# A change to a kernel

A Trainium2 kernel in Tile. Each change is traced through the code before it is run; then its result is given, and at the end why.

## The inputs

From the reference program:

~~~python
D_MODEL = 1024
BATCH = 1
SEQ = 512
DEPTH = 2
HEAD_DIM = 64
N_HEADS = D_MODEL // HEAD_DIM
SB_HEADS = N_HEADS // 2
NSA_HEADS = N_HEADS - SB_HEADS
NSA_KV_GROUPS = 2
FOX_HEADS = N_HEADS
CMP_LEN = 32
CMP_STRIDE = 16
SEL_LEN = 64
SEL_TOP = 16
WINDOW = 512
N_BRANCH = 3
Q_BLOCK = 128
ROPE_THETA = 500000.0
ROT_DIM = HEAD_DIM // 4
D_FF = 256 * ((8 * D_MODEL // 3 + 255) // 256)
CONV_WIDTH = 3
NORM_EPS = 1e-6
N_EVEN = (DEPTH + 1) // 2
N_ODD = DEPTH // 2
SB_W = SB_HEADS * HEAD_DIM
NSA_QW = NSA_HEADS * HEAD_DIM
NSA_KVW = NSA_KV_GROUPS * HEAD_DIM
EVEN_SPLITS = (SB_W, SB_W, SB_W, NSA_QW) + (NSA_KVW,) * 6 + (NSA_HEADS * N_BRANCH,)
EVEN_IN = sum(EVEN_SPLITS)
FOX_W = FOX_HEADS * HEAD_DIM
ODD_SPLITS = (FOX_W, FOX_W, FOX_W, FOX_HEADS)
ODD_IN = sum(ODD_SPLITS)
kernel_name = 'hybrid_stickbreak_nsa_fox_convffn'
_drawn_inputs = setup_inputs
def setup_inputs(seed: int = 0) -> dict:
    key = jax.random.key(seed)
    k = jax.random.split(key, 17)
    def nrm(kk, shape, scale):
        return jax.random.normal(kk, shape, jnp.float32) * scale
    d = D_MODEL
    lc = CMP_LEN * HEAD_DIM
    return {
        'x': nrm(k[0], (BATCH, SEQ, d), 1.0),
        'attn_norm': 1.0 + nrm(k[1], (DEPTH, d), 0.02),
        'ffn_norm': 1.0 + nrm(k[2], (DEPTH, d), 0.02),
        'ev_w_in': nrm(k[3], (N_EVEN, d, EVEN_IN), d ** -0.5),
        'ev_cmp_pos_k': nrm(k[4], (N_EVEN, CMP_LEN, HEAD_DIM), 0.2),
        'ev_cmp_pos_v': nrm(k[5], (N_EVEN, CMP_LEN, HEAD_DIM), 0.2),
        'ev_cmp_w_k': nrm(k[6], (N_EVEN, lc, HEAD_DIM), lc ** -0.5),
        'ev_cmp_w_v': nrm(k[7], (N_EVEN, lc, HEAD_DIM), lc ** -0.5),
        'ev_w_out': nrm(k[8], (N_EVEN, SB_W + NSA_QW, d), (SB_W + NSA_QW) ** -0.5),
        'od_w_in': nrm(k[9], (N_ODD, d, ODD_IN), d ** -0.5),
        'od_b_f': 2.0 + nrm(k[10], (N_ODD, FOX_HEADS), 0.5),
        'od_w_out': nrm(k[11], (N_ODD, FOX_W, d), FOX_W ** -0.5),
        'ffn_w_in': nrm(k[12], (DEPTH, d, 2 * D_FF), d ** -0.5),
        'ffn_conv_w': nrm(k[13], (DEPTH, CONV_WIDTH, D_FF), CONV_WIDTH ** -0.5),
        'ffn_conv_b': nrm(k[14], (DEPTH, D_FF), 0.02),
        'ffn_w_out': nrm(k[15], (DEPTH, D_FF, d), D_FF ** -0.5),
        'final_norm': 1.0 + nrm(k[16], (d,), 0.02),
    }
def setup_inputs(seed=0):
    import zlib
    import numpy as np
    out = dict(_drawn_inputs(seed))
    spreads = {}
    factors = {'attn_norm': 3.165,
     'ffn_norm': 2.782,
     'ev_cmp_pos_k': 8.0,
     'ffn_conv_b': 4.187,
     'final_norm': 2.864}
    for name, (base, spread) in spreads.items():
        noise = np.random.default_rng([zlib.crc32(name.encode()), seed]).standard_normal(out[name].shape)
        drawn = base * np.exp(spread * noise) if base else spread * noise
        out[name] = jnp.asarray(drawn.astype(out[name].dtype))
    for name, factor in factors.items():
        out[name] = (out[name] * factor).astype(out[name].dtype)
    return out
~~~

## The kernel

This version passes the check below. Parts that the changes do not touch are left out, as marked.

~~~python
from collections import deque
from contextlib import ExitStack
import numpy as np
import concourse.bass as bass
import concourse.tile as tile
from concourse import mybir
from concourse._compat import with_exitstack
F32 = mybir.dt.float32
F32R = mybir.dt.float32r
BF = mybir.dt.bfloat16
AF = mybir.ActivationFunctionType
ALU = mybir.AluOpType
AX = mybir.AxisListType
PSUM = bass.MemoryType.PSUM
P = 128
SEQ = 512
D = 1024
NK = D // P
NF = 22
NB = SEQ // P
NEG = -1.0e30
EPS = 1e-6
POFF = ({0: 0, 1: 512, 3: 896, 2: 1024}, {2: 1280, 0: 1536, 1: 2048, 3: 2432})
TGRP = (((0, 0),), ((0, 1), (0, 3)), ((0, 2), (1, 2)), ((1, 0),), ((1, 1), (1, 3)))
EOFF = [256, 0, 384, 768]
# ... lines 26 to 33 stand in the diff
    def add(self, *gens):
        self.q.extend([g, False] for g in gens)
    def _start(self, n):
        for it in self.q[:n]:
            if not it[1]:
                it[1] = True
                next(it[0])
    def step(self, n):
        while n > 0 and self.q:
            self._start(2)
# ... lines 44 to 49 left out
    def all(self):
        while self.q:
            self.step(1)
    def get(self, d, key):
        while key not in d:
            self.step(1)
        return d[key]
class Ordered:
    def __init__(self, tc, engine, on, dma=False):
        self.tc, self.engine, self.on, self.dma = tc, engine, on, dma
# ... lines 60 to 72 left out
        self.prio, self.take, self.give, self.lat = prio, take, give, lat
# ... lines 74 to 80 left out
class Plan:
    LAG = 0.08
    def __init__(self, begin, wait, **bufs):
        self.bufs = {n: [(0.0, i) for i in range(b)] for n, b in bufs.items()}
# ... lines 85 to 88 left out
    def add(self, eng, cost, fn, *deps, prio=5.0, take=(), give=(), lat=0.0):
        j = Job(eng, cost, fn, [d for d in deps if d is not None], prio, take, give, lat)
        self.jobs.append(j)
        return j
    def _when(self, j):
        t = self.free[j.eng]
        for d in j.deps:
            if d.end is None:
                return None
            if d.eng != j.eng:
                t = max(t, d.end + (0.25 if d.eng == "PE" else self.LAG))
# ... lines 100 to 107 left out
    def run(self):
        while self.jobs:
            best = None
            ready = {}
            for j in self.jobs:
                t = self._when(j)
                if t is not None:
                    ready.setdefault(j.eng, []).append((t, j))
            assert ready, "the plan is stuck"
            for r in ready.values():
                t0 = min(t for t, _ in r)
                t, j = min((x for x in r if x[0] <= t0 + self.wait.get(x[1].eng, 0.03)), key=lambda x: x[1].prio)
                if best is None or t < best[0]:
# ... lines 121 to 129 left out
            for n in j.give:
                for n, i in [(n, 0)] if isinstance(n, str) else [g for g in n.got if g[0] == "b"]:
                    self.bufs[n].append((j.end + (0.17 if j.eng == "PE" else 0.0), i))
# ... lines 133 to 135 left out
def trunk(ctx, tc, A):
    nc = tc.nc
    inorder = [False]
    pe, act, dve, pool, sp = [Ordered(tc, e, inorder, e is nc.sync)
# ... lines 140 to 143 left out
    wp = EP(tc.tile_pool(name="wp", bufs=2))
    pp = EP(tc.tile_pool(name="pp", bufs=2, space=PSUM))
    def mm(out, l, r, st, sp_, on=False):
        pe.matmul(out, l, r, start=st, stop=sp_, skip_group_check=on)
    def bank(n, name):
        return pp.tile([P, SEQ], F32, tag=f"b{n}", bufs=1, name=name)
    turns = deque((0, 1))
    names = dict(t=2, o=3)
    def mm_bank():
        turns.rotate(-1)
        return bank(turns[-1], "mm")
# ... lines 155 to 160 left out
        return pp.tile([P, 2, SEQ], F32, tag="s", bufs=2, name="s")
    def s_bank():
        return s_banks()[:, 0]
    def table(last=None):
        if last is None:
# ... lines 166 to 169 left out
    X, XX = [], []
    def load_x(c, ahead=None):
        t = xp.tile([P, 2, SEQ], F32, tag=f"x{c // 2}", name=f"x{c // 2}")
        XX[c // 2:] = [t]
        for h in range(2):
            if ahead:
                ahead[h]()
            sp.dma_start(t[:, h], A["x"][c + h])
            X[c + h:] = [t[:, h]]
# ... lines 179 to 190 left out
    def load_consts(pool0):
        mz.append(pool0.tile([P, SEQ], F32, name="mz"))
        for t, n in ((ones, "ones"), (ident, "ident"), (mz[0], "mz"), (mk, "mk"), (conv, "conv")):
            sp.dma_start(t, A[n])
    def warm():
        z = wp.tile([P, SEQ], BF, tag="sq", bufs=2, name="zero")
        pool.memset(z, 0.0)
        ps = bank(names["t"], "t")
# ... lines 199 to 202 left out
        return [wp.tile(wide, F32R, tag=t, bufs=2, name=t)[:, :, 0:shape[2]] for t in ("whi", "wlo")]
    fed = [None]
    def weights(src, shape, alloc=None, behind=None):
        w = wp.tile(shape, F32, tag="wraw", bufs=2, name="wraw")
        h, l = alloc(shape) if alloc is not None else weight_parts(shape)
        sp.dma_start(w, src)
        with ExitStack() as es:
            if behind is not None:
                es.enter_context(tc.issue_after(behind))
            act.copy(h, w)
            dve.tensor_sub(l, w, h.bitcast(F32))
        return h, l
    def unit(src, use, ps=None, hl=None):
        h, l = weights(src, [P, NK, P]) if hl is None else hl
        yield
        ps = mm_bank() if ps is None else ps()
        for k in range(NK):
# ... lines 220 to 222 left out
            if k == NK - 1:
                use(ps)
            yield
    def vgroup(srcs, n, use, allocs=(None, None)):
        ws = [weights(s, [P, NK // 2, n], a) for s, a in zip(srcs, allocs)]
        yield
        for tb in range(NB):
            t = slice(tb * P, tb * P + P)
            ps = mm_bank()
            for k in range(NK):
# ... lines 233 to 237 left out
                if k == NK - 1:
                    use(tb, ps)
# ... lines 240 to 242 left out
    def squares(c, eng=pool):
        sq = wp.tile([P, SEQ], F32, tag="sq", bufs=2, name="sq")
        act.activation(sq, X[c], AF.Square)
        if c == 0:
            ACC[0] = cp.tile([P, SEQ], F32, tag="acc", name="acc")
            eng.tensor_copy(ACC[0], sq)
        else:
            eng.tensor_add(ACC[0], ACC[0], sq)
# ... lines 251 to 253 left out
    def scale_x(c, layer):
# ... lines 255 to 257 left out
        act.activation(XH[c], X[c], AF.Copy, scale=g)
        dve.scalar_tensor_tensor(XL[c], X[c], g, XH[c].bitcast(F32), op0=ALU.mult, op1=ALU.subtract)
# ... lines 260 to 262 left out
    def inv_sqrt(r, ss, n):
        t = wp.tile([P, SEQ], F32, tag="sq", bufs=2, name="rs_t")
        u = wp.tile([P, SEQ], F32, tag="sq", bufs=2, name="rs_u")
# ... lines 266 to 272 left out
    def acc_parts():
        return [wp.tile([P, SEQ], F32R, tag="sq", bufs=2, name=n) for n in ("acch", "accl")]
# ... lines 275 to 279 left out
    def norm_stats():
        h, l = acc_parts()
        act.copy(h, ACC[0])
        acc_low(h, l)
        ps = s_bank()
        ones_sum(ps, h, l)
        inv_sqrt(rstd, ps, SEQ)
        d = wp.tile([P, NB, P], F32, tag="sq", bufs=2, name="diag")
        dve.tensor_mul(d, rstd.rearrange("p (b q) -> p b q", b=NB), ident.unsqueeze(1).to_broadcast([P, NB, P]))
        dve.tensor_reduce(rtok, d, axis=AX.X, op=ALU.add)
# ... lines 290 to 296 left out
    def put_v(vt, h0, nh, tb, ps, c0):
        src = ps[:, c0:c0 + nh * 64].rearrange("p (h d) -> p h d", d=64)
# ... lines 299 to 301 left out
    class Mixer:
# ... lines 303 to 309 left out
        def weights(self, src, shape, place=None, token="w", split=None):
            box, n, self.seq = {}, shape[1] * shape[2], self.seq + 1
            p = 1.2 + 0.001 * self.seq
            def load():
                box["w"] = wp.tile(shape, F32, tag="wraw", bufs=2, name="wraw")
                w = box["w"] if split is None else box["w"].rearrange("p (m k) c -> p m k c", k=split)
                sp.dma_start(w, src)
            def hi():
                box["h"], box["l"] = place(shape) if place else weight_parts(shape)
                act.copy(box["h"], box["w"])
            a = self.plan.add("SP", 0.35, load, self.prev_load, prio=p, take=("wraw",), lat=3.3)
            b = self.plan.add("ACT", 0.19 + 0.00085 * n, hi, a, prio=p, take=(token,))
            c = self.plan.add("DVE", 0.16 + 0.00104 * n, lambda: dve.tensor_sub(box["l"], box["w"], box["h"].bitcast(F32)),
                              b, prio=p, give=("wraw",))
            self.prev_load = a
            return box, c
        def dense(self, w, k0, n, mv, after=(), end=True):
            box, j = {}, None
            for k in range(n):
                def step(k=k):
# ... lines 330 to 335 left out
                j = self.plan.add("PE", 0.69, step, w[1], j, *(after if k == 0 else ()), prio=100 + self.seq,
# ... lines 337 to 341 left out
        def evac(self, bj, scale, tag, bufs, token=None, own=None):
            b, j = bj
            box = {}
            def fn():
                box["f"] = evac(own or self.qp, b["ps"], scale, tag, bufs)
            return box, self.plan.add("DVE", 0.69, fn, j, prio=1, give=(b["job"],), take=(token,) if token else ())
        def halves(self, bj, scale, tag, bufs):
            box, j = self.evac(bj, scale, "sq", 2, "sq", wp)
            def hi():
                box["h"], box["l"] = [self.qp.tile([P, SEQ], F32R, tag=t, bufs=bufs, name=t) for t in (tag + "h", tag)]
                act.copy(box["h"], box["f"])
            j = self.plan.add("ACT", 0.62, hi, j, prio=1.1, take=(tag,))
            return box, self.plan.add("DVE", 0.69, lambda: dve.tensor_sub(box["l"], box["f"], box["h"].bitcast(F32)), j, prio=1.1, give=("sq",))
        def split(self, fj, hi_, lo_, take=(), give=()):
            box, j = fj
            def hi():
                box["h"], box["l"] = [self.qp.tile([P, SEQ], F32R, tag=t, bufs=n, name=t) for t, n in (hi_, lo_)]
                act.copy(box["h"], box["f"])
            j = self.plan.add("ACT", 0.62, hi, j, prio=1.1, take=take)
            j = self.plan.add("DVE", 0.69, lambda: dve.tensor_sub(box["l"], box["f"], box["h"].bitcast(F32)), j, prio=1.1, give=give)
            return box, j
        def values(self, srcs, n, places, out, more=None):
            ws = [self.weights(a, [P, NK // 2, n], *p) for a, p in zip(srcs, places)]
            last, j = None, None
            for tb in range(NB):
                t = slice(tb * P, tb * P + P)
                box = {}
                for k in range(0, NK, 2):
                    def step(k=k, t=t, box=box):
# ... lines 371 to 387 left out
        def project(self, A_wo, ms, a, n, OH, OL, after, use=None):
# ... lines 389 to 393 left out
                j = self.plan.add("DVE", 0.69, lambda m=m, b=b: dve.tensor_add(X[m], X[m], b["ps"]), j, prio=1, give=(b["job"],))
                if use is not None:
                    use(m, j)
        def feed(self, m, layer, j):
            g = ng[:, layer, m:m + 1]
            box = {}
            def square():
                box["sq"] = wp.tile([P, SEQ], F32, tag="sq", bufs=2, name="sq")
# ... lines 402 to 404 left out
            def add():
                if m == 0:
                    pool.tensor_copy(ACC[0], box["sq"])
                else:
                    fed[0] = (dve if m == NK - 1 else pool).tensor_add(ACC[0], ACC[0], box["sq"]).ins
# ... lines 410 to 419 left out
        def pair(self, n, q, k, vt, vh, done=None, sb=False, bias=None, gate=None, gj=None, cmp=None, o=None, first=True, last=True,
# ... lines 421 to 424 left out
            sj = []
# ... lines 426 to 466 left out
                    j = plan.add("DVE", d, lambda lv=lv, ii=ii, w2=w2: dve.scalar_tensor_tensor(
                        lv(), B["s", ii][:, :, 0:w2], 0.0, lv(), op0=ALU.max, op1=ALU.add), j, prio=2 + u)
# ... lines 469 to 477 left out
                    j = plan.add("DVE", d, lambda ii=ii, w2=w2, ev=ev: dve.tensor_sub(ev(), B["s", ii][:, :, 0:w2], ev()), j,
                                 prio=2 + u, give=("s",))
# ... lines 480 to 561 left out
            own = ("b",) if cmp or (first and not head) else ()
            if tie and first:
                own = ("b", "b")
# ... lines 565 to 581 left out
            return plan.add("DVE", 0.7, lambda: dve.tensor_sub(ob["l"], B["o"], ob["h"].bitcast(F32)), a, prio=1, give=(oj,))
# ... lines 583 to 611 left out
        def cmp_transpose(self, c, ready, u):
# ... lines 613 to 617 left out
            def hi():
                c["pc"] = self.ap.tile([P, SEQ], F32R, tag="pc", bufs=1, name="pc")
                act.copy(c["pc"][0:64], c["pt"][0:64])
            t = j = plan.add("PE", 0.45, T, ready, prio=21 + u, take=("b", "pc"), give=("cs",))
            j = plan.add("ACT", 0.6, hi, j, prio=1)
            return plan.add("DVE", 0.7, lambda: dve.tensor_sub(c["pc"][64:128], c["pt"][0:64], c["pc"][0:64].bitcast(F32)), j,
                            prio=1, give=(t,))
    def proj(m, srcs, o, use=None):
# ... lines 626 to 629 left out
        ps = mm_bank()
        k = 0
        for (h, l), kn in ws:
            for kk in range(kn):
# ... lines 634 to 637 left out
                if k == n:
                    dve.tensor_add(X[m], X[m], ps)
                    if use is not None:
                        use(m)
                yield
    def layer0():
        with ExitStack() as es:
            qp = es.enter_context(tc.tile_pool(name="qp0", bufs=2))
            c0 = es.enter_context(tc.tile_pool(name="c0", bufs=1))
            ap = es.enter_context(tc.tile_pool(name="ap0", bufs=2))
            sm = SM[0] = es.enter_context(tc.tile_pool(name="sm0", bufs=1))
            rc = c0.tile([P, SEQ], F32, tag="rc", name="rc")
            rs = c0.tile([P, SEQ], F32, tag="rs", name="rs")
            OH = [c0.tile([P, SEQ], F32R, name=f"oh{c}") for c in range(4)]
            OL = [c0.tile([P, SEQ], F32R, name=f"ol{c}") for c in range(4)]
# ... lines 653 to 662 left out
            def rope(f):
                s = ap.tile([P, SEQ], F32, tag="swp", bufs=1, name="swp")
                pool.memset(s, 0.0)
                for b in (0, 64):
                    sp.dma_start(s[b:b + 8], f[b + 8:b + 16])
                    sp.dma_start(s[b + 8:b + 16], f[b:b + 8])
# ... lines 669 to 671 left out
            def q_use(key, rp):
                def use(ps):
# ... lines 674 to 677 left out
                return use
            def k_use(key, rp, tag="k"):
                def use(ps):
# ... lines 681 to 684 left out
                return use
            def v_use(key):
                def use(tb, ps):
# ... lines 688 to 697 left out
                return use
# ... lines 699 to 719 left out
            raw = [wp.tile([P, NK, P], F32, tag="wraw", bufs=2, name="wraw"),
                   flat(ap.tile([P, 2, SEQ], F32, tag="lt", bufs=2, name="wraw"), NK)]
            hl = [weight_parts([P, NK, P]) for _ in first]
            act.dma_start(ng, A["ng"])
            for c in range(0, NK, 2):
                k = slice(c, c + 2)
                wl = [lambda n=n, u=u: sp.dma_start(raw[n][:, k], U[u][:, k]) for n, u in enumerate(first)]
# ... lines 727 to 729 left out
            for c in range(NK):
# ... lines 731 to 733 left out
                act.copy(hl[n][0][:, k], raw[n][:, k])
# ... lines 735 to 738 left out
            def both():
                yield
                ps = [mm_bank() for _ in first]
# ... lines 742 to 748 left out
            def later(use):
                return lambda ps: held.append((use, ps))
            own = lambda sh: [flat(ap.tile([P, NK // 2, 280], F32R, tag=t, bufs=1, name=t), NK) for t in ("vhi", "vlo")]
            fl.add(both(), unit(U[1], later(q_use(1, False)), lambda: bank(2, "mm"), weights(U[1], [P, NK, P], own)),
                   unit(U[5], k_use(1, False), lambda: bank(3, "mm")), unit(U[2], q_use(2, False), s_bank))
            load_consts(c0)
            for c in range(NK):
                squares(c, dve)
            fl.step(NK + 1)
            fl._start(2)
            fl.step(NK + 4)
            norm_stats()
            for use, ps in held:
                use(ps)
            dve.tensor_scalar(nrt, rtok, -1.0, None, op0=ALU.mult)
            sp.dma_start(rc, A["ropec"])
            sp.dma_start(rs, A["ropes"])
            sp.dma_start(cm, A["cmask"])
            sp.dma_start(cv, A["cvalid"])
            fl.all()
            plan = Plan(dict(PE=33.7, ACT=24.0, DVE=34.4, POOL=18.0, SP=16.0), dict(PE=0.03), wraw=2, w=2, vw=1, b=4, s=2, e=2, ph=2, lt=2, q=3, k=2, qf=2, qh=2, swp=1, xa=1, xb=1, cs=1, pc=1, sq=2)
            M = Mixer(plan, qp, ap)
            v_own = lambda sh: tuple(ap.tile(sh, F32R, tag=t, bufs=1, name=t) for t in ("vhi", "vlo"))
            def rope(fj, give=()):
# ... lines 773 to 778 left out
                ds = [plan.add("SP", 0.66, lambda a=a, c=c: sp.dma_start(b["s"][a:a + 8], f["f"][c:c + 8]), j, z, prio=0, lat=1.7)
# ... lines 780 to 784 left out
                return f, plan.add("DVE", 0.7, lambda: dve.tensor_add(f["f"], f["f"], b["s"]), t, prio=1, give=("swp", *give))
# ... lines 786 to 801 left out
            def blocks(key):
                f, j = M.evac(M.unit(U[12 if key == "k" else 13]), 1.0, "k", 2, "k")
                b = {}
                def alloc():
# ... lines 806 to 809 left out
                    sp.dma_start(b["pt"], A["pos" + key])
                w = plan.add("SP", 0.45, alloc, v0, prio=2, take=("xa", "xb"), lat=3.0)
                w2 = plan.add("SP", 0.45, lambda: sp.dma_start(b["wc"], A["wc" + key]), w, prio=2, lat=3.5)
                ds = []
                for g in range(2):
                    r = slice(g * 64, g * 64 + 64)
                    ds.append(plan.add("SP", 0.7, lambda g=g, r=r: sp.dma_start(b["t2"][0:64, g], f["f"][r]), j, w, prio=1, lat=1.8))
                    ds.append(plan.add("SP", 0.7, lambda g=g, r=r: sp.dma_start(b["t2"][64:128, g, 0:SEQ - 1], f["f"][r, 1:SEQ]), j, w,
# ... lines 818 to 820 left out
                        def add(g=g, half=half):
                            v = b["t2"][:, g, half * 16:half * 16 + 496]
                            v = v.rearrange("p (c r two) -> p r c two", r=8, two=2)[:, :, :, 0]
                            pb = b["pt"][:, half * 8:half * 8 + 8].unsqueeze(2).to_broadcast([P, 8, 31])
                            dve.tensor_add(b["gt"][:, half * 8:half * 8 + 8, g], v, pb)
                        j = plan.add("DVE", 0.58, add, *ds, j, prio=1.8)
                return b, plan.add("DVE", 0.0, lambda: None, j, w2, prio=1)
            def compressed_keys():
# ... lines 829 to 843 left out
                def table_():
                    r["tab"] = sm.tile([64, 2, 62], F32, name="ctab")
                    sp.dma_start(r["tab"], A["ctab"])
# ... lines 847 to 852 left out
                j = plan.add("PE", 3.2, products, j, prio=40, take=("b",), give=("xa", "xb"))
                j = plan.add("DVE", 0.21, take, j, prio=1, give=(j,))
                ds = [plan.add("SP", 0.66, lambda a=a, c=c: sp.dma_start(r["ks"][a:a + 8], r["kf"][c:c + 8]), j, z, prio=0, lat=1.6)
                      for a, c in ((0, 8), (8, 0))]
                j = plan.add("DVE", 0.63, turn, *ds, tb, prio=1)
                ds = [plan.add("SP", 0.7, lambda g=g: sp.dma_start(r["bd"][g * 64:g * 64 + 64, g, 0:31], r["kc"][:, g]), j, prio=0, lat=2.0)
# ... lines 859 to 861 left out
            def compressed_values():
# ... lines 863 to 868 left out
                def hi():
                    r["vc"] = sm.tile([64, 2, 64], F32R, name="vc")
                    act.copy(r["vc"][0:62, 0], r["ps"][0:62, 0:64])
# ... lines 872 to 875 left out
                j = pj = plan.add("PE", 2.0, products, j, prio=40, take=("b",), give=("xa", "xb"))
                j = plan.add("ACT", 0.21, hi, j, prio=1)
                j = plan.add("DVE", 0.21, lambda: dve.tensor_sub(r["vc"][0:62, 1], r["ps"][0:62, 0:64], r["vc"][0:62, 0].bitcast(F32)), j,
                             prio=1, give=(pj,))
                ds = []
                for g in range(2):
                    c = slice(64 * g, 64 * g + 64)
                    for t, d in ((g * 32, 0), (64 + g * 32, 0), (g * 32, 1)):
                        ds.append(plan.add("SP", 0.7, lambda g=g, c=c, t=t, d=d: sp.dma_start(
# ... lines 885 to 904 left out
            def again():
                X.clear()
# ... lines 907 to 916 left out
            part = lambda ms, a, n, after, use=None: M.project(A["wo0"], ms, a, n, OH, OL, after, use)
# ... lines 918 to 936 left out
            plan.run()
            inorder[0] = False
            hand_over(plan)
    layer0()
    def ffn(layer, nl, final):
        H = NK // 2
        W = SEQ // 2
        LO, HI = slice(0, W), slice(W, SEQ)
        with ExitStack() as es:
# ... lines 946 to 952 stand in the diff
            GH, GL, GJ = {}, {}, {}
            B = {n: [fp.tile([P, H, w], F32R, tag=f"{n}{x}", bufs=1, name=f"{n}{x}") for x in "hl"]
                 for n, w in (("b1", W), ("b2", SEQ), ("t1", SEQ), ("t3", SEQ))}
# ... lines 956 to 962 stand in the diff
            def gate(c, box, *deps):
                cw = conv[:, layer, c]
                def tap2():
                    box["t"] = fp.tile([P, SEQ], F32, tag="tt", bufs=1, name="tt")
                    act.activation(box["t"], box["a"], AF.Identity, bias=cw[:, 3:4], scale=cw[:, 2:3])
                def tap(n):
                    a, t = box["a"], box["t"]
                    dve.scalar_tensor_tensor(t[:, n:], a[:, :SEQ - n], cw[:, 2 - n:3 - n], t[:, n:], op0=ALU.mult, op1=ALU.add)
                p = 1.1 + 0.0001 * c
                j = add("ACT", 0.65, tap2, *deps, prio=p, take=("tt",))
# ... lines 973 to 975 left out
            def gated(c, box, *deps):
                p = 1.1 + 0.0001 * c
                j = add("DVE", 0.69, lambda: dve.tensor_mul(box["b"], box["b"], box["t"]), *deps, prio=p, give=("tt",))
                def out():
                    GH[c], GL[c] = g_tile("gh"), g_tile("gl")
                    return GH[c]
                j = add("ACT", 0.62, lambda: act.copy(out(), box["b"]), j, prio=p, take=("g",))
                GJ[c] = add("DVE", 0.69, lambda: dve.tensor_sub(GL[c], box["b"], GH[c].bitcast(F32)), j, prio=p, give=("b",))
            def norm():
# ... lines 985 to 989 left out
                def start():
                    ps["t"] = wp.tile([P, SEQ], F32, tag="sq", bufs=2, name="rs_t")
                    ps["u"] = wp.tile([P, SEQ], F32, tag="sq", bufs=2, name="rs_u")
# ... lines 993 to 995 left out
                j = add("PE", 0.5, stats, acc, prio=0, take=("s",))
                a = add("DVE", 0.5, start, j, prio=0, take=("sq", "sq"))
                j = add("ACT", 0.72, lambda: act.activation(ps["u"], ps["s"], AF.Ln, bias=eps, scale=1.0 / D), a, prio=0, give=("s",))
                j = add("ACT", 0.72, lambda: act.activation(r, ps["u"], AF.Exp, scale=-0.5), j, prio=0)
                j = add("DVE", 0.69, lambda: dve.tensor_mul(ps["u"], r, r), j, prio=0)
                j = add("DVE", 0.75, lambda: dve.scalar_tensor_tensor(ps["u"], ps["t"], -0.5, ps["u"], op0=ALU.mult, op1=ALU.mult), j, prio=0)
                yield add("DVE", 0.75, lambda: dve.scalar_tensor_tensor(r, ps["u"], 1.5, r, op0=ALU.add, op1=ALU.mult), j, prio=0,
                          give=("sq", "sq"))
            nj = norm()
            next(nj)
            def plain(c, root):
                box = {}
                ps = []
                for u in range(2):
                    w = M.weights(A["wfi"][layer, 2 * c + u], [P, NK, P]) if c else (dict(h=first[u][0], l=first[u][1]), None)
                    lastu = (c, u) == (PLAIN - 1, 1)
                    bx, j = {}, None
                    for k in range(NK):
                        def step(k=k, w=w, bx=bx):
                            if k == 0:
                                bx["ps"] = mm_bank()
                            h, l = w[0]["h"][:, k], w[0]["l"][:, k]
                            mm(bx["ps"], h, XH[k], k == 0, False)
                            mm(bx["ps"], l, XH[k], False, False)
                            mm(bx["ps"], h, XL[k], False, k == NK - 1)
                        give = (("w",) if k == NK - 1 else ()) + (("slot",) if lastu else ())
                        j = add("PE", 0.685, step, w[1], j, prio=100 + c, take=("mm",) if k == 0 else (), give=give)
                        if (c, u, k) == (0, 0, NK - 2):
                            root.append(next(nj))
                    ps.append((bx, j))
                def fa():
                    box["a"] = fp.tile([P, SEQ], F32, tag="a", bufs=2, name="a")
                    dve.tensor_mul(box["a"], ps[0][0]["ps"], rstd)
                def fb():
                    box["b"] = fp.tile([P, SEQ], F32, tag="b", bufs=2, name="b")
                    dve.tensor_mul(box["b"], ps[1][0]["ps"], rstd)
                j = add("DVE", 0.69, fa, ps[0][1], root[0], prio=1, take=("a",), give=("mm",))
                t = gate(c, box, j)
                j = add("DVE", 0.69, fb, ps[1][1], prio=1, take=("b",), give=("mm",))
                gated(c, box, t, j)
                return ps[1][1]
            def sums(k, root):
                x = {}
                def norm(c):
                    x[c] = g_tile("gh", F32)
                    dve.scalar_tensor_tensor(x[c], X[c], ng[:, nl - 1, c:c + 1], rstd, op0=ALU.mult, op1=ALU.mult)
                    if c >= H:
                        x["d1"], x["d3"] = g_tile("gl", F32), g_tile("gl", F32)
                p = 2 + 0.1 * k
                j = add("DVE", 0.75, lambda: norm(k), root[0], prio=p, take=("g",))
                j = add("DVE", 0.75, lambda: norm(k + H), j, prio=p, take=("g",))
                eng, e, cost = (pool, "POOL", 0.74) if True else (dve, "DVE", 0.42)
# ... lines 1048 to 1059 left out
            def seven(c):
                w, box, sm, sj = [None] * 4, {}, {}, {}
                n0 = c * 0.001
                def load(u, pool_, tag):
                    def fn():
                        t = pool_.tile([P, NK, P], F32, tag=tag, bufs=2, name=tag)
                        sp.dma_start(t, A["wfi"][layer, 2 * c + u])
                        w[2 * u], w[2 * u + 1] = t[:, 0:H], t[:, H:NK]
                    return fn
                lb = add("SP", 0.35, load(1, fp, "wb"), M.prev_load, prio=1 + n0, take=("wb",), lat=3.3)
                la = M.prev_load = add("SP", 0.35, load(0, wp, "wraw"), lb, prio=1 + n0, take=("wraw",), lat=3.3)
                def total(n, x, y, *deps, give=()):
                    def fn():
                        sm[n] = wp.tile([P, H, P], F32, tag="sq", bufs=2, name="sr")
                        dve.tensor_add(sm[n], x(), y())
                    sj[n] = order[2] = add("DVE", 0.69, fn, *deps, order[2], prio=1.2 + n0, take=("sr",), give=give)
                def cross():
                    sm["p3"] = fp.tile([P, H, P], F32, tag="sp", bufs=1, name="sp")
                    pool.tensor_add(sm["p3"], w[0], w[2])
                parts, pj = {}, {}
                def part(n, x, *deps, give=()):
                    def hi():
# ... lines 1082 to 1084 left out
                        act.copy(parts[n][0], x())
                    j = order[0] = add("ACT", 0.62, hi, *deps, order[0], prio=1.2 + n0, take=("slot",))
                    pj[n] = add("DVE", 0.69, lambda: dve.tensor_sub(parts[n][1], x(), parts[n][0].bitcast(F32)), j, prio=1.2 + n0, give=give)
                total("p1", lambda: w[2], lambda: w[3], lb)
                part("a1", lambda: w[0], la)
                sj["p3"] = add("POOL", 1.48, cross, la, lb, prio=1.2 + n0, take=("sp",))
                total("p2", lambda: sm["p1"], lambda: w[0], sj["p1"], la)
                part("p2", lambda: sm["p2"], sj["p2"])
                part("p1", lambda: sm["p1"], sj["p2"], give=("sr",))
                part("p3", lambda: sm["p3"], sj["p3"], give=("sp",))
                total("p4", lambda: sm["p2"], lambda: w[1], pj["p2"], pj["p1"], give=("sr",))
                part("p4", lambda: sm["p4"], sj["p4"], give=("sr",))
                part("a2", lambda: w[1], sj["p3"], give=("wraw",))
                part("b2", lambda: w[3], sj["p3"], give=("wb",))
                def product(j, n, m, place, *deps, more=False, give=()):
                    t, cols = MV[m]
                    def fn():
                        if j == 0:
                            box["s"] = s_banks()
                        if place in names:
                            r = box[j] = bank(names[place], place)[:, 0:W]
                        else:
                            r = box[j] = box["s"][:, place, 0:W]
# ... lines 1108 to 1113 left out
                    own = ("s",) if j == 0 else (place,) if place in names else ()
                    order[1] = add("PE", 1.45, fn, pj[n], order[1], *TJ, *deps, prio=100 + c, take=own, give=("slot", *give))
# ... lines 1116 to 1120 left out
                def first_a():
                    box["a"] = fp.tile([P, SEQ], F32, tag="a", bufs=2, name="a")
                    act.copy(av(LO), box[0])
                def first_b():
                    box["b"] = fp.tile([P, SEQ], F32, tag="b", bufs=2, name="b")
# ... lines 1126 to 1130 left out
                j = product(2, "p1", "t1", "o")
                v = take("DVE", 0.42, lambda: dve.tensor_sub(av(HI), bv(LO), box[2]), j, u, give=("o",))
                j = product(3, "p3", "t3", 1)
                c22 = take("DVE", 0.42, lambda: dve.tensor_sub(bv(HI), av(HI), box[3]), j, v)
                j = product(4, "p4", "b22", "t")
                c12 = take("DVE", 0.42, lambda: dve.tensor_sub(av(HI), box[4], av(HI)), j, c22, give=("t",))
                j = product(5, "a2", "b21", 0, kept, u, more=True)
                c11 = take("ACT", 0.36, lambda: act.copy(av(LO), box[5]), j)
                t = gate(c, box, c11, c12)
# ... lines 1140 to 1153 stand in the diff
                    act.copy(w["h"], w["w"])
                j = M.prev_load = add("SP", 0.35, load, M.prev_load, prio=q, take=("wo",), lat=2.8)
# ... lines 1156 to 1173 stand in the diff
                for c in cs:
                    seven(c)
            xj = {}
            def keep(m, j):
                xj[m] = j
            root = []
            for c in range(PLAIN):
                plain(c, root)
                if c == 0:
                    for k in range(H):
                        sums(k, root)
            done = PLAIN
            for p in range(1, len(PARTS)):
                c0, c1 = PARTS[p - 1]
                sevens(range(done, c1))
                done = max(done, c1)
                for m in range(NK):
                    if m % 2 == 0 and done < min(PARTS[p][1], c1 + 4):
                        seven(done)
                        done += 1
                    out(m, p - 1, keep if final and p == len(PARTS) - 1 else None)
            sevens(range(done, NF))
            p = len(PARTS) - 1
            tb = add("ACT", 1.3, lambda: table(silu[-1]), GJ[NF - 1], prio=50)
            def tokens():
                c0, c1 = PARTS[p]
                raw, wt, wj, XT, XJ, S = {}, {}, {}, {}, {}, {}
                fin = {}
                end = order[1]
                for h in range(2):
# ... lines 1204 to 1210 stand in the diff
                                raw[h, k] = t[:, k - k0]
                        lj = M.prev_load = add("SP", 0.35, load, M.prev_load, prio=q, take=(tag,), lat=3.3)
                        for k in range(k0, k1):
                            def hi(k=k, h=h):
                                i = count[0] % NK
                                count[0] += 1
                                wt[h, k] = [xp.tile([P, SEQ], F32R, tag=f"{t}{i}", name=f"w{t}") for t in ("xh", "xl")]
                                act.copy(wt[h, k][0], raw[h, k])
                            j = order[0] = add("ACT", 0.62, hi, lj, order[0], prio=q, take=("slot",))
                            wj[h, k] = add("DVE", 0.69, lambda k=k, h=h: dve.tensor_sub(wt[h, k][1], raw[h, k], wt[h, k][0].bitcast(F32)), j,
                                           prio=q, give=(tag,) if k == k1 - 1 else ())
                for h in range(2):
                    for t0 in range(0, NB, 2):
                        bx = {}
                        def turn(h=h, t0=t0, bx=bx):
                            bx["ps"] = s_banks()
                            for t in range(2):
                                for i in range(4):
                                    pe.transpose(bx["ps"][:, t, i * P:i * P + P], X[4 * h + i][:, (t0 + t) * P:(t0 + t) * P + P], ident)
                        j = add("PE", 0.9, turn, end, *(xj[m] for m in range(4 * h + 4)), prio=202.5 + 0.1 * h, take=("s",))
                        for t in (t0, t0 + 1):
                            def copy(h=h, t=t, bx=bx):
                                if h == 0:
                                    XT[t] = g_tile("gh", F32), g_tile("gl", F32)
                                act.copy(XT[t][h], bx["ps"][:, t % 2])
                            XJ[t, h] = add("ACT", 0.62, copy, j, XJ.get((t, 0)), XJ.get((t - 1, h)), prio=1.3, take=() if h else ("g",),
                                           give=("s",) if t % 2 else ())
                def rows():
                    fin["n"] = fp.tile([P, H, SEQ], F32, tag="t3h", bufs=1, name="ngr")[:, 0:2]
                    sp.dma_start(fin["n"], A["ngr"])
                nj = add("SP", 0.35, rows, M.prev_load, end, prio=2, lat=4.0)
                def product(h, t):
                    bx, j = {}, None
                    for k in range(c1 - c0):
                        def step(k=k):
                            if k == 0:
                                bx["ps"] = mm_bank()
                            (wh, wl), gh, gl = wt[h, k], GH[c0 + k][:, t * P:t * P + P], GL[c0 + k][:, t * P:t * P + P]
                            mm(bx["ps"], gh, wh, k == 0, False)
                            mm(bx["ps"], gh, wl, False, False)
                            mm(bx["ps"], gl, wh, False, k == c1 - c0 - 1)
                        j = add("PE", 0.685, step, wj[h, k], GJ[c0 + k], j, fo[0], prio=210, take=("mm",) if k == 0 else (),
                                give=("slot",) if t == NB - 1 else ())
                    fo[0] = j
                    return add("DVE", 0.69, lambda: dve.tensor_add(XT[t][h], XT[t][h], bx["ps"]), j, XJ[t, h], prio=1, give=("mm",))
                def square(h, t, j):
                    def fn():
                        if h == 0:
                            S[t] = fp.tile([P, SEQ], F32, tag="ab"[t // 2], bufs=2, name="ss")
                        sq = wp.tile([P, SEQ], F32, tag="sq", bufs=2, name="sq")
                        act.activation(sq, XT[t][h], AF.Square, accum_out=S[t][:, h:h + 1])
                    return add("ACT", 0.75, fn, j, tb, prio=1, take=("sq", "ab"[t // 2]) if h == 0 else ("sq",), give=("sq",))
# ... lines 1263 to 1273 left out
                    b = add("DVE", 0.1, lambda: dve.tensor_scalar(col(2), col(0), 1.0 / D, EPS, op0=ALU.mult, op1=ALU.add), deps[0], prio=2)
# ... lines 1275 to 1278 left out
                def ahead(h, t, *deps):
                    def fn():
                        if h == 0:
                            Y[t] = fp.tile([P, H, SEQ], F32, tag="t1h" if t == NB - 1 else "t1l", bufs=1, name="y")
                        dve.tensor_mul(Y[t][:, h], XT[t][h], fin["n"][:, h])
                    return add("DVE", 0.69, fn, *deps, prio=1)
                sj, yj = {}, {}
                for h in range(2):
                    for t in range(NB):
                        j = product(h, t)
                        if t >= NB - 2:
                            yj[t, h] = ahead(h, t, j, nj, end, yj.get((t, 0)))
                        sj[t, h] = square(h, t, j)
                        if h == 0:
                            continue
                        r = root_of(t, sj[t, 0], sj[t, 1])
                        for g in range(2):
                            dst = A["out"][t * P:t * P + P, g * SEQ:g * SEQ + SEQ]
                            if t < NB - 2:
# ... lines 1298 to 1300 left out
                                add("SP", 0.35, lambda t=t, g=g, dst=dst: sp.dma_start(dst, XT[t][g]), o, prio=5, lat=2.0)
                            elif (t, g) == (NB - 1, 0):
                                o = add("DVE", 0.45, lambda t=t: dve.tensor_scalar(Y[t][:, 0], Y[t][:, 0], S[t][:, 7:8], None, op0=ALU.mult), r, yj[t, 0], prio=1)
                                add("SP", 0.35, lambda t=t, dst=dst: sp.dma_start(dst, Y[t][:, 0]), o, prio=5, lat=2.0)
                            else:
# ... lines 1306 to 1309 left out
                                else:
                                    add("SP", 0.35, lambda t=t, g=g, dst=dst: sp.dma_start(dst, Y[t][:, g]), o, prio=5, lat=2.0)
            if final:
# ... lines 1313 to 1320 left out
    def layer1():
        with ExitStack() as es:
            qp = es.enter_context(tc.tile_pool(name="qp1", bufs=2))
            ap = es.enter_context(tc.tile_pool(name="ap1", bufs=2))
            c1 = es.enter_context(tc.tile_pool(name="c1", bufs=1))
            sm = SM[0] = es.enter_context(tc.tile_pool(name="sm1", bufs=1))
# ... lines 1327 to 1334 left out
            sp.dma_start(bf, A["bf"])
# ... lines 1336 to 1343 left out
            sp.dma_start(st, A["uo"])
            act.copy(uo, st)
            Q, K, VT = {}, {}, {}
            U = A["wu1"]
            def q_use(key):
                def use(ps):
                    Q[key] = evac(qp, ps, 0.125, "q", 3)
                return use
            def k_use(key):
                def use(ps):
                    K[key] = evac(qp, ps, 1.0, "k", 3)
                return use
            def v_use(g):
                def use(tb, ps):
# ... lines 1358 to 1372 left out
                return use
# ... lines 1374 to 1376 left out
            def cums():
                h, l = [t[:, :, 0:16] for t in lp]
                act.copy(h, lf)
                dve.tensor_sub(l, lf, h.bitcast(F32))
                ps = s_bank()
                for tb in range(NB):
                    for t in lp:
                        mm(ps[:, tb * P:SEQ], t[:, tb], uo[:, 0:SEQ - tb * P], tb == 0 and t is lp[0], tb == NB - 1 and t is lp[1])
                cs = wp.tile([16, SEQ], F32, tag="sq", bufs=2, name="csum")
                act.activation(cs, ps[0:16], AF.Copy, scale=-1.0)
                sp.dma_start(cd, cs)
            plan = Plan(dict(PE=0.0, ACT=-1.0, DVE=0.0, POOL=-5.0, SP=-5.0), dict(PE=0.03), wraw=2, w=2, vw=1, b=4, s=2, e=2, ph=2, q=3, k=3, cb=2, vt=2, sq=2)
            M = Mixer(plan, qp, ap)
            def gates(p):
# ... lines 1391 to 1393 left out
                for n, i in enumerate(order):
                    w = P * (i + 1)
                    def load(i=i, w=w):
                        if i == order[0]:
                            b["cb"] = ap.tile([P, 2, 1280], F32, tag="cb", bufs=2, name="cb")
                        sp.dma_start(b["cb"][:, :, EOFF[i]:EOFF[i] + w], cd[2 * p:2 * p + 2, 0:w].unsqueeze(0).to_broadcast([P, 2, w]))
# ... lines 1400 to 1411 left out
            fl.step(NK + 1)
            norm_stats()
            q_use(0)(held[0])
            fl.get(VT, 0)
            fl.step(3)
# ... lines 1417 to 1435 left out
            part = lambda ms, a, n, after, use=None: M.project(A["wo1"], ms, a, n, OH, OL, after, use)
# ... lines 1437 to 1461 left out
def _consts():
    f = np.float32
    inv = (f(500000.0) ** (-(np.arange(8, dtype=f) * f(2.0) / f(16)))).astype(f)
    def rope(pos):
# ... lines 1466 to 1468 left out
        S = np.zeros((64, len(pos)), f)
# ... lines 1470 to 1472 left out
    C, S = rope(np.arange(SEQ))
# ... lines 1474 to 1488 left out
def layout(inp):
# ... lines 1490 to 1496 left out
    sq, sk, sv, nq, kc, vc, ksl, vsl, kwn, vwn, g = [w[:, o[n]:o[n + 1]] for n in range(11)]
    nq = nq.reshape(D, 8, 64)[:, NPERM].reshape(D, 512)
    g = g.reshape(D, 8, 3)[:, NPERM].reshape(D, 24)
    a["wu0"] = _units(np.concatenate([sq, sk, nq, kc, vc, ksl, kwn], 1))
    for n, v in enumerate((sv[:, :256], sv[:, 256:], np.concatenate([vsl, vwn, g], 1))):
        a[f"wv0_{n}"] = _vg(v)
    wo = i["ev_w_out"][0].reshape(16, 64, D)
    a["wo0"] = _units(wo[list(range(8)) + [8 + h for h in NPERM]].reshape(D, D))
# ... lines 1505 to 1517 left out
    a["wfl"] = i["ffn_w_out"][1].reshape(NF, P, 2, SEQ)[PARTS[-1][0]:].transpose(2, 1, 0, 3)
# ... lines 1519 to 1534 left out
~~~

## The check

Each version is built for the chip and then run in the instruction-level simulator with its race detector on. The run must end, and the outputs must be finite and agree with the reference within bounds. A version can fail by a data race, a semaphore race, a deadlock, NaN or inf, wrong values, a read of memory that it has not written, or a refusal by the build. The simulator fills memory that was never written with NaN and refuses most reads of bytes that still belong to an earlier tile. Tile gives a tile its slot at its first write; tiles of one tag take their slots in the order in which the code first writes them, while other ready work may be reordered; a deadlock over slots is found when the kernel is built.

## Change 1, to the kernel above

~~~diff
--- before.py
+++ after.py
@@ -26,8 +26,8 @@
 SBGRP = ((3,), (0, 2), (1,))
 SMGRP = ((1,), (3,), (0, 2))
 NPERM = [0, 4, 1, 5, 2, 6, 3, 7]
-PARTS = ((0, 6), (6, 12), (12, 17), (17, 22))
-PLAIN = 6
+PARTS = ((0, 4), (4, 11), (11, 17), (17, 22))
+PLAIN = 4
 class Fill:
     def __init__(self):
         self.q = []
@@ -946,7 +946,7 @@
             fp = es.enter_context(tc.tile_pool(name=f"fp{layer}", bufs=2))
             first = [weights(A["wfi"][layer, u], [P, NK, P], behind=fed[0] if u else None) for u in range(2)]
             plan = Plan(dict(PE=0.0, ACT=2.6, DVE=2.6, POOL=4.9, SP=-5.0), dict(PE=0.03), wraw=2, wb=2, wo=2, w=2, mm=2, s=2, t=1, o=1,
-                        a=2, tt=1, b=2, g=10, sr=2, sp=1, slot=NK, sq=2)
+                        a=2, tt=1, b=2, g=11, sr=2, sp=1, slot=NK, sq=2)
             plan.bufs["w"], plan.bufs["slot"] = [], []
             add = plan.add
             M = Mixer(plan, None, None)
@@ -956,7 +956,7 @@
             MV = dict(b11=("b1", LO), b21=("b2", LO), b22=("b2", HI), t1=("t1", LO), t2=("t1", HI), t3=("t3", LO), t4=("t3", HI))
             TJ = []
             def g_tile(t, dt=F32R):
-                return fp.tile([P, SEQ], dt, tag=t, bufs=10, name=t)
+                return fp.tile([P, SEQ], dt, tag=t, bufs=11, name=t)
             def split(h, l, x, n, prio, *deps, take=(), give=()):
                 j = add("ACT", 0.19 + 0.00085 * n, lambda: act.copy(h(), x()), *deps, prio=prio, take=take)
                 return add("DVE", 0.16 + 0.00104 * n, lambda: dve.tensor_sub(l(), x(), h().bitcast(F32)), j, prio=prio, give=give)
@@ -1140,14 +1140,14 @@
                 j = product(6, "b2", "t4", 1, c22, more=True)
                 c21 = take("DVE", 0.42, lambda: dve.tensor_sub(bv(LO), bv(LO), box[6]), j, give=("s",))
                 gated(c, box, t, c21)
-            fo = [None]
+            fo, pl, XO = [None], [None], {}
             def out(m, p, use=None):
                 c0, c1 = PARTS[p]
                 n = c1 - c0
                 w, bx = {}, {}
                 q = 1.3 + 0.01 * p + 0.001 * m
                 def load():
-                    w["w"] = fp.tile([P, 6, P], F32, tag="wo", bufs=2, name="wo")[:, 0:n]
+                    w["w"] = fp.tile([P, 7, P], F32, tag="wo", bufs=2, name="wo")[:, 0:n]
                     sp.dma_start(w["w"], A["wfo"][layer, m][:, c0:c1])
                 def hi():
                     w["h"], w["l"] = weight_parts([P, n, P])
@@ -1156,18 +1156,27 @@
                 j = add("ACT", 0.19 + 0.00085 * n * P, hi, j, prio=q, take=("w",))
                 wj = add("DVE", 0.16 + 0.00104 * n * P, lambda: dve.tensor_sub(w["l"], w["w"], w["h"].bitcast(F32)), j, prio=q, give=("wo",))
                 j = fo[0]
+                onto = use is None or final
+                def place():
+                    bx["ps"] = mm_bank()
+                    if onto:
+                        act.copy(bx["ps"], X[m])
+                sj = pl[0] = add("ACT", 0.62, place, XO.get(m), pl[0], prio=q, take=("mm",)) if onto else None
                 for k in range(n):
                     def step(k=k):
-                        if k == 0:
-                            bx["ps"] = mm_bank()
+                        if k == 0 and not onto:
+                            place()
                         h, l, gh, gl = w["h"][:, k], w["l"][:, k], GH[c0 + k], GL[c0 + k]
-                        mm(bx["ps"], h, gh, k == 0, False)
-                        mm(bx["ps"], l, gh, False, False)
-                        mm(bx["ps"], h, gl, False, k == n - 1)
+                        mm(bx["ps"], h, gh, k == 0 and not onto, False, onto)
+                        mm(bx["ps"], l, gh, False, False, onto)
+                        mm(bx["ps"], h, gl, False, k == n - 1, onto)
                     give = (("w",) if k == n - 1 else ()) + (("g",) * n if (k, m) == (n - 1, NK - 1) else ())
-                    j = add("PE", 0.685, step, wj, j, GJ[c0 + k], prio=200 + p, take=("mm",) if k == 0 else (), give=give)
+                    j = add("PE", 0.685, step, wj, j, sj, GJ[c0 + k], prio=200 + p, take=("mm",) if k == 0 and not onto else (), give=give)
                 fo[0] = j
-                j = add("DVE", 0.69, lambda: dve.tensor_add(X[m], X[m], bx["ps"]), j, prio=1, give=("mm",))
+                if onto:
+                    j = XO[m] = add("ACT", 0.62, lambda: act.copy(X[m], bx["ps"]), j, prio=1, give=("mm",))
+                else:
+                    j = add("DVE", 0.69, lambda: dve.tensor_add(X[m], X[m], bx["ps"]), j, XO.get(m), prio=1, give=("mm",))
                 if use is not None:
                     use(m, j)
             def sevens(cs):
@@ -1204,7 +1213,7 @@
                     for tag, own, k0, k1 in (("wb", fp, 0, 2), ("wraw", wp, 2, 4), ("wo", fp, 4, c1 - c0)):
                         q = 1.4 + 0.01 * h + 0.001 * k0
                         def load(tag=tag, own=own, k0=k0, k1=k1, h=h):
-                            t = own.tile([P, 6 if tag == "wo" else NK, P], F32, tag=tag, bufs=2, name=tag)
+                            t = own.tile([P, 7 if tag == "wo" else NK, P], F32, tag=tag, bufs=2, name=tag)
                             t = t.rearrange("p a b -> p (a b)")[:, 0:(k1 - k0) * SEQ].rearrange("p (k s) -> p k s", s=SEQ)
                             sp.dma_start(t, A["wfl"][h][:, k0:k1])
                             for k in range(k0, k1):
~~~

### Trace

**Step 1. The hunks in order.**
- Hunk 1: `PARTS = ((0, 4), (4, 11), (11, 17), (17, 22))`, `PLAIN = 4`. Part lengths go from 6, 6, 5, 5 to 4, 7, 6, 5.
- Hunk 2: plan token `g` goes from 10 to 11; `mm=2` is unchanged.
- Hunk 3: `g_tile` bufs go from 10 to 11, for tags `gh` and `gl`.
- Hunk 4: `fo, pl, XO` are introduced; the `wo` tile becomes [P, 7, P].
- Hunk 5: `out` gains `place`, an ACT job that takes an `mm` token, calls `mm_bank()` and copies X[m] into PSUM. The matmuls then run without start, and ACT copies the bank back into X[m].
- Hunk 6: the `wo` tile in `tokens` gets the same 7 blocks.

**Step 2. Shapes and space.** Does `wo` hold every part? Its longest part is 7 blocks, and `[:, 0:n]` with n = 4, 7, 6 fits. In `tokens`, c1-c0 = 5, so the `wo` load covers k = 4 only: 512 of 896 elements. Growth per partition is 2 x 512 B for `wo` plus 2 x 2048 B for `gh` and `gl`, 5 KiB in all. The total cannot be formed, because some pools and many tile lines are left out. `weight_parts([P, 7, P])` slices `[:, :, 0:shape[2]]` of a `wide` tile whose definition is omitted; nothing is concluded from it.

**Step 3. The new operands.** `act.copy(bx["ps"], X[m])` writes fp32 from SBUF to PSUM on ScalarE, and the copy back reads fp32 PSUM. The Trainium skill's PSUM page lets ScalarE read and write PSUM with 4-byte dtypes, so both are legal.

**Step 4. Does a matmul without start add to what ACT wrote?** The PSUM page says that ScalarE writes leave the written bits alone, and that a matmul without start adds where the bit is set and overwrites where it is clear. In `plain`, `mm(bx["ps"], h, XH[k], k == 0, False)` writes a whole bank with start at k = 0. That leaves the bits of that bank set on the columns it wrote. A bank so used would accumulate onto X[m] properly. Whether each seeded bank has been so used depends on the order, but earlier projections also go through banks of tags `b0` and `b1`. The values are not the first concern.

**Step 5. When can `place` run?** Its job is `add("ACT", 0.62, place, XO.get(m), pl[0], prio=q, take=("mm",))`. For part 0, m = 0, `XO` is empty and `pl[0]` is None. `Plan.add` drops None dependencies, so the job has none and needs only one `mm` token. The old job that took `mm` was a PE step behind `wj` and `GJ[c0 + k]`, and so came after the gated values. That restraint has gone for the token.

**Step 6. The plan by hand, first trips.** `Plan(dict(PE=0.0, ACT=2.6, DVE=2.6, ...), ..., mm=2)`. The `plain` jobs are ahead in the list, and the out jobs join the same `plan`.
- t = 0: PE runs c = 0, u = 0, k = 0, taking token 1 of 2. Its `mm_bank()` rotates the deque to some bank; call it A.
- PE has k = 1..7 of u = 0 and k = 0 of u = 1 ready together at prio 100. `min` keeps the first in list order, so u = 0 goes on at 0.685 each, up to about 5.48 (a little later where the prio-0 stats job cuts in).
- t = 2.6: ACT becomes free. Weight splits need `w`, and `plan.bufs["w"], plan.bufs["slot"] = [], []` leaves none until u = 0 ends. The norm's ACT jobs wait on stats and then on the DVE start job; `tap2` waits on `fa`. `place` of (part 0, m = 0) has nothing to wait for and the second token is free. `run` chooses the earliest time over engines, so it is picked at about 2.6, before u = 1 asks for a bank at 5.48. Even if a norm job takes ACT for 0.72 first, there is time.

So `place(0)` calls `mm_bank()` second, receives the other bank, B, and fills it with X[0].

**Step 7. When is B released?** `bx["ps"]` of out m = 0 is read last by `act.copy(X[m], bx["ps"])`, which follows its n = 4 PE steps. Each step depends on `GJ[c0 + k]` for k = 0..3, that is, on all four plain channels. B is therefore held through the whole of `plain`.

**Step 8. Can `plain` live on one token?** u = 0 gives its token back in `fa`. At that time u = 1, k = 0 on PE and `place(1)` on ACT both want it. If `place(1)` takes it, both tokens are held by out jobs that need `GJ`, no plain step can get one, and `assert ready, "the plan is stuck"` is where that leads. If PE wins (it comes first in the list, so ties in `t < best[0]` favour it), the plan goes on. The omitted lines of `_when` decide this fork, so both sides are followed.

**Step 9. The side on which PE wins.** The bank is not chosen by the token's index: `turns.rotate(-1)` and `return bank(turns[-1], "mm")` alternate strictly by call.
- call 1: c = 0, u = 0 gets A.
- call 2: `place(0)` gets B.
- call 3: c = 0, u = 1 gets A, freed by `fa`. This is fine.
- call 4: whichever comes next gets B. That is c = 1, u = 0, or `place(1)`.

The tag has `bufs=1`, so the call-4 tile's first write must wait for the release of the `place(0)` tile. With c = 1, u = 0 as call 4, its PE matmul waits for out m = 0 to finish. Out m = 0 needs GJ[1], which needs that very matmul's result through `fa`, `gate` and `gated`. The cycle is closed. With `place(1)` as call 4, ACT's write waits for the same release while it holds the last token, and the plan has no token for c = 1.

Does a later `place(0)` save it? Any call inside the run of 8 plain bank requests, held past the next two requests, meets the same alternation. Only a place after the last plain request would avoid it, and no dependency asks for that.

**Step 10. Remaining places.** `onto = use is None or final` is False for a non-final call given a `use`, and that branch keeps the PE `take`. `XO.get(m)` orders the add after the earlier write of X[m]. The 11 `g` slots equal the 4 + 7 of the first two parts. `seven` uses `s`, `t` and `o`, not `mm`, so it does not relieve the cycle. None of these comes before the cycle.

**Step 11. Forecast.** The first fault should be the early `place`: it holds an `mm` bank from about 2.6 in the plan, while `plain` still needs both banks alternately and out needs the values of `plain`. Either the plan gets stuck or the slot cycle over `b0`/`b1` is found at build. Both are a deadlock. Space and written bits rank behind, as possible only.

Verdict before the run: it deadlocks (chance of passing: 7 in 100).

### Result

The version deadlocked.

~~~text
DeadlockException: Deadlock detected!
Tile mm_2999 (needed by I-3000, InstMatmult from kernel.py::65) is waiting for a slot of tag 'b2' of pool 'pp' (bufs=1); all of that tag's slots are held by mm_2899.
Tile wraw_3068 (needed by I-3069, InstDMACopy from kernel.py::65) is waiting for a slot of tag 'wraw' (without tag= or offset=, a tile's tag is its name) of pool 'wp' (bufs=2); all of that tag's slots are held by wraw_2926, wraw_3019.
Tile whi_3049 (needed by I-3051, InstTensorCopy from kernel.py::65) is waiting for a slot of tag 'whi' (without tag= or offset=, a tile's tag is its name) of pool 'wp' (bufs=2); all of that tag's slots are held by whi_2917, whi_2992.
If the tiles on a line above must be live at the same time, raise bufs= for their tag or give some of them another tag.
  line 1540, in kernel: with tile.TileContext(nc) as tc:
~~~

## Trying a fix

Step 9 of the trace found it: mm_2899, the bank filled early by `place`, keeps the single slot of tag b2 while mm_2999 needs it on the next turn. The wraw_3068 and whi_3049 lines are likely weights queued behind. `place` needs the last plain request as a dependency.

~~~diff
--- before.py
+++ after.py
@@ -1188,5 +1188,5 @@
             root = []
             for c in range(PLAIN):
-                plain(c, root)
+                pl[0] = plain(c, root)
                 if c == 0:
                     for k in range(H):
~~~

`plain` returns the last PE step of its second unit, so the first `place` follows all 8 plain bank requests, and the later ones follow through `pl`. Requests and releases then alternate in one order. Both banks were last written by full-width matmuls with start, so their bits should be set if no left-out use intervenes. Remaining risks are the 5 KiB of growth, the seeded sums, and `out` overwriting X before `sums` has read it; they look moderate. Chance of passing: 72 in 100.

The patched version passed the check.

The run confirms that ordering the first `place` after the last plain unit removes the deadlock; it was not run on a chip. The patch cures the fault and gives up only seeding during `plain`. The new dependency names only the last step of the last unit; the order among the 8 requests rests on `prio=100 + c` and list order, and partly on lines of `_when` and `run` that are left out. "last written by full-width matmuls with start" is inexact: start is set only at `k == 0`. The message does not name the tiles' roles.

## Why change 1 failed

The rule is that an `mm` token counts free banks but does not choose one: `mm_bank()` alternates by call, on tags with `bufs=1`. The tile of the second call after it therefore waits for its release, even when a token is free, and that wait is a deadlock when the release needs what the waiting tile is to produce. Before the change, `out` took its bank in the PE step for k = 0, behind its weights and `GJ[c0]`. Of these, `GJ[c0]` put the first such request behind the first gated channel only.

On a chip. The build stops while the instructions are being ordered, so no program exists and nothing reaches a chip.

The trace in hindsight. The outcome and its cause were reached. Steps 5, 7 and 9 decided it: the seed has no dependency, its tile is held until `GJ[0]` to `GJ[3]` exist, and the banks alternate by call.

Step 11 is false in "slot cycle over `b0`/`b1`": the message names `b2`. The line that gives these banks to the feed-forward part is not printed. Its "Both are a deadlock" is loose as well: a stuck plan would stop at the kernel's own `assert ready`, before any cycle over slots is looked for. Step 6 is wrong in "k = 1..7 of u = 0 and k = 0 of u = 1 ready together": each step of `plain` depends on the one before it through `j`, so only one step of u = 0 is ready at a time; the order that the step draws from it stands. Step 1 is wrong that `fo` is introduced: `fo = [None]` stood there before, and only `pl` and `XO` are new.

The result settles the fork of steps 8 and 9: the plan finished without "the plan is stuck", and the cycle over slots stopped the build. That the seed is exactly call 2, as step 6 has it, is not shown. Step 4 left the written bits open; the patched version keeps these seeded matmuls and passes the simulator.

To carry over. When a job that takes a rotating one-slot bank loses its data dependencies, check whether the planner can place it among earlier users of the same rotation, and whether its release needs results that those users have yet to produce.
